# A change to a kernel

A Trainium2 kernel in raw Bass. Each change is traced through the code before it is run; then its result is given, and at the end why.

## The inputs

From the reference program:

~~~python
D_MODEL = 1024
BATCH = 1
SEQ = 256
DEPTH = 2
POOL_GROUPS = 4
POOL_GROUP_DIM = 128
POOL_WIDTH = POOL_GROUPS * POOL_GROUP_DIM
POOL_WINDOWS = (2, 4, 8, 16)
LRU_HEADS = 10
LRU_HEAD_DIM = 128
LRU_WIDTH = LRU_HEADS * LRU_HEAD_DIM
CONV_WIDTH = 4
LRU_C = 8.0
D_FF = 2816
EPS = 1e-6
IN_WIDTH = POOL_WIDTH + 2 * LRU_WIDTH + 2 * D_MODEL
GRID_W = 64
CTX_LEN = 256
N_MIXERS = 2
RMS_EPS = 1e-6
RW_HEAD = 64
RW_WIDTH = D_MODEL
RW_HEADS = RW_WIDTH // RW_HEAD
W_LORA = 64
A_LORA = 64
RW_IN_COLS = 4 * RW_WIDTH + 2 * (W_LORA + A_LORA)
RW_MIX_COLS = 3 * RW_WIDTH + 2 * (W_LORA + A_LORA)
GN_EPS = 64e-5
DA_HEADS = 8
DA_HEAD = 64
DA_VHEAD = 2 * DA_HEAD
DA_QW = DA_HEADS * 2 * DA_HEAD
DA_VW = DA_HEADS * DA_VHEAD
DA_GW = DA_VW
DA_IN_COLS = 2 * DA_QW + DA_VW + DA_GW
SUBLN_EPS = 1e-5
ROPE_THETA = 10000.0
ROPE_FREQS = DA_HEAD // 4
Q_BLOCK = 128
N_A = (DEPTH + 1) // 2
N_B = DEPTH // 2
_drawn_inputs = setup_inputs
def setup_inputs(seed=0):
    out = dict(first_inputs(seed))
    for name, value in second_inputs(seed + 1).items():
        if name != "x":
            out[name + "_2"] = value
    return out
def setup_inputs(seed=0):
    import zlib
    import numpy as np
    out = dict(_drawn_inputs(seed))
    spreads = {}
    factors = {'norm_ffn1': 4.375,
     'norm_mix': 3.768,
     'pool_b': 6.376,
     'conv_b': 3.109,
     'lru_b_a': 8.0,
     'lru_b_x': 8.0,
     'norm_ffn2': 5.512,
     'final_norm': 2.673,
     'norm_g_2': 6.323,
     'rw_w2_2': 64.0,
     'rw_a0_2': 6.805,
     'rw_a2_2': 7.511,
     'rw_ka_2': 2.861,
     'rw_gn_g_2': 64.0,
     'rw_gn_b_2': 64.0,
     'da_qn_2': 64.0,
     'da_kn_2': 64.0,
     'da_lam_2': 5.321,
     'da_subln_2': 64.0,
     'rw_kk_2': 8.0}
    for name, (base, spread) in spreads.items():
        noise = np.random.default_rng([zlib.crc32(name.encode()), seed]).standard_normal(out[name].shape)
        drawn = base * np.exp(spread * noise) if base else spread * noise
        out[name] = jnp.asarray(drawn.astype(out[name].dtype))
    for name, factor in factors.items():
        out[name] = (out[name] * factor).astype(out[name].dtype)
    return out
~~~

## The kernel

This version passes the check below. Parts that the changes do not touch are left out, as marked.

~~~python
import math
import numpy as np
import concourse.bass as bass
from concourse import mybir
F32 = mybir.dt.float32
ALU = mybir.AluOpType
ACT = mybir.ActivationFunctionType
AX_X = mybir.AxisListType.X
P = 128
D = 1024
DC = D // P
T = 256
# ... lines 13 to 22 left out
SLOT_TILES = 16
# ... lines 24 to 32 left out
    at, n = {}, 0
    for name, size in sizes:
        at[name] = n
# ... lines 36 to 39 left out
HEAD = 64
PAIRS = D // (2 * HEAD)
# ... lines 42 to 45 left out
CHUNK = 64
STEPS = T2 // CHUNK
LEVELS = 6
GROUPS = STEPS // 2
TURNS = PAIRS * GROUPS
U_BANKS = ((1, 256), (0, 256))
# ... lines 52 to 62 left out
MOD_CHUNKS = 4
# ... lines 64 to 79 left out
def constants():
# ... lines 81 to 83 left out
    table = {
# ... lines 85 to 87 left out
        "earlier": np.tile(1.0 * (i[:, None] < i[None, :]), (2, 1)),
        "one": np.tile(np.eye(CHUNK), (2, 1)),
        "writes_before": np.tile(np.concatenate([i[:, None] < i[None, :], i[:, None] <= i[None, :]], 1), (2, 1)),
    }
    for level in range(LEVELS):
# ... lines 93 to 97 left out
        else:
            table[f"below{level}"] = np.tile(below | (i[:, None] == i[None, :]), (2, 1))
# ... lines 100 to 123 left out
def quad_plan(slots, pairs_of_unit):
    plan = []
    for i in range(slots):
        units = {}
# ... lines 128 to 139 left out
    def __init__(self, after=None, follow=None, **lanes):
# ... lines 141 to 159 left out
        for one in passed:
# ... lines 161 to 207 left out
        for i, units in enumerate(DOWN_PLAN):
# ... lines 209 to 244 left out
    for i, bank in enumerate((3, 4, 1, 2, 0, 6, 7, 5)):
# ... lines 246 to 252 left out
def second_a_order():
# ... lines 254 to 258 left out
        for bank in UNIT_BANKS:
# ... lines 260 to 264 left out
    left = [o.bank(name) for name in o.in_lane["main"]]
# ... lines 266 to 280 left out
def scan_tiles(q, place):
    pair, g = divmod(q, GROUPS)
    inside, ahead, behind = 0 <= pair < PAIRS, pair + 1 < PAIRS, pair >= 1
# ... lines 284 to 307 left out
    for *name, by in scan_tiles(0, "ahead"):
# ... lines 309 to 464 left out
        self.inverse_begun = [new(f"inverse_begun_{b}") for b in range(2)]
        self.t_full = [new(f"t_full_{b}") for b in range(2)]
        self.t_masked = [new(f"t_masked_{b}") for b in range(2)]
        self.xy_full = [new(f"xy_full_{b}") for b in range(2)]
# ... lines 469 to 478 left out
    def __init__(self, whole, at=0):
        self.whole, self.at = whole, at
        self.size = whole.shape[1]
    def take(self, *shape):
        n = math.prod(shape)
        assert self.at + n <= self.size, (self.at, n, self.size)
        part = self.whole[:, self.at:self.at + n]
        self.at += n
        if len(shape) == 2:
            return part.rearrange("p (a b) -> p a b", a=shape[0])
        if len(shape) == 3:
            return part.rearrange("p (a b c) -> p a b c", a=shape[0], b=shape[1])
        if len(shape) == 4:
            return part.rearrange("p (a b c d) -> p a b c d", a=shape[0], b=shape[1], c=shape[2])
        return part
# ... lines 494 to 502 left out
class PeStream:
    def __init__(self, nc, pe, ring, psum, s):
        self.nc, self.pe, self.ring, self.psum, self.s = nc, pe, ring, psum, s
# ... lines 506 to 516 left out
    def bank(self, name, n=T):
        left = self.order.one_round_before(name)
        if left is not None:
            self.pe.wait_ge(self.s.dve_taken if left[0] == "dve" else self.s.act_taken, left[1])
# ... lines 521 to 546 left out
        mm = self.nc.tensor.matmul(out, self.ring[:, slot % RING, i * P:(i + 1) * P], rhs, start=start, stop=stop)
# ... lines 548 to 554 left out
    def finish(self, slots):
# ... lines 556 to 558 left out
        left = self.to_release + (self.k % SLOT_TILES != 0) + slots - used
        if left:
            self.pe.drain().then_inc(self.s.slot_used, left)
        self.to_release = 0
def build(nc, weights, ada_in, x_in, p1_in, lam_in, const_in, ctx_in, p2_in, c_in, lora_in, lam_vec_in, out):
    s = Semaphores(nc)
    psum = nc.alloc_psum_tensor("psum", [P, BANKS, 512], F32)
# ... lines 566 to 586 left out
    s_state = keep.take(2, HEAD)
# ... lines 588 to 598 left out
    second = Arena(arena, first.at)
# ... lines 600 to 657 left out
    by_pair = on_ring.take(4 * SLOT_TILES * P).rearrange("p (b w d j t) -> p b w d j t", b=2, w=2, d=2, t=2 * CHUNK)
    bk, ar = by_pair[:, :, 0], by_pair[:, :, 1]
    prod = v_part.take(STEPS, CHUNK + 1), second.take(STEPS, CHUNK + 1)
    norm_buf = second.take(T2)
    scan_at = second.at
# ... lines 663 to 669 stand in the diff
    uv = second.take(2, 4, P)
    kv_buf = (second.take(4 * HEAD), second.take(4 * HEAD))
    squares_turned = Arena(arena, second.at).take(6, 4, SQUARE)
    s_decayed = Arena(arena, second.at + 6 * 4 * SQUARE).take(2, HEAD)
# ... lines 674 to 706 left out
    maxima, sums = on_scan.take(2, 2), on_scan.take(2, 2)
# ... lines 708 to 710 left out
        at = lay * NP1 + P1[name] + i
# ... lines 712 to 717 left out
    def chunks(a, d):
        a = a.rearrange("p (s j t) -> p s j t", s=2, t=CHUNK)
# ... lines 720 to 726 left out
    def direction(n, d, eng, tt, ts, link, t_):
# ... lines 728 to 735 left out
        a4, w4, t4 = (chunks(a, 0) for a in (a_, w_of(n)[:, d, :], t_))
        ar_, bk_ = ar[:, b, d, :, :], bk[:, b, d, :, :]
        tt(blocks(ar_[:, :, 0:CHUNK]), kk_, blocks(prod[d][:, :, 0:CHUNK]), ALU.mult)
        tt(blocks(ar_[:, :, CHUNK:]), r_, blocks(prod[d][:, :, 1:]), ALU.mult)
        link(tt(t4, kk_, a4, ALU.mult))
        link(tt(blocks(bk_[:, :, 0:CHUNK]), t4, w4, ALU.mult))
        link(ts(a_, a_, p2_col("ka", n), one_minus_ka[:, n:n + 1], ALU.mult, ALU.add))
        link(tt(t4, k_, a4, ALU.mult))
        done = s.first_backward_ready if eng_is_vector(n, d) else s.pair_ready
        tt(blocks(bk_[:, :, CHUNK:]), t4, w4, ALU.mult).then_inc(done, 1)
        if not eng_is_vector(n, d):
            eng.wait_ge(s.pair_ready, pairs_ready(n, d))
# ... lines 748 to 753 stand in the diff
        @block.sync
        def _(sp):
            for dst, src in ((x, x_in), (p1, p1_in)):
                sp.dma_start(dst, src).then_inc(s.loaded, 16)
# ... lines 758 to 784 left out
            for q in range(TURNS):
# ... lines 786 to 790 left out
                for f in range(P // SQUARE):
                    rows = slice(f * SQUARE, (f + 1) * SQUARE)
# ... lines 793 to 798 left out
                for dst, rows, landed in ((uv[CHUNK:P, b, :, :], slice(4, 6), s.v_landed[b]),
                                          (bk_t[:, b, :, :], slice(0, 4), s.bk_landed[b])):
# ... lines 801 to 814 left out
        def _(pe):
# ... lines 816 to 818 left out
            def modulation(i, sums_):
                pe.wait_ge(s.mod_summed, 2 * (i + 1))
                out_ = st.bank(("mod", i), 2 * MOD_CHUNKS)
                for k in range(2 * MOD_CHUNKS):
                    mm = nc.tensor.matmul(out_[:, k:k + 1], sums_[:, k % 2, k // 2 * P:(k // 2 + 1) * P], mean_of_d[:, 0:1],
# ... lines 824 to 831 left out
            for lay in range(LAYERS):
                xgs = [xg[:, kc, :] for kc in range(DC)]
                def up(ffn, f, i):
# ... lines 835 to 841 left out
                    def block(bank, n, left, kind, right):
                        last = bank.shape[1] // P - 1
                        for pair in range(DC // 2):
                            mm = nc.tensor.matmul(bank[:, n * P:(n + 1) * P], left[:, kind, pair, :], right[:, pair, :],
# ... lines 846 to 877 left out
                def down(ffn, f):
                    out_ = {}
                    for i, units in enumerate(DOWN_PLAN):
# ... lines 881 to 914 left out
                def quad_products(name, plan, n_pairs, halves_, forms_, before):
                    out_ = {}
# ... lines 917 to 981 left out
            head_sums = c_view("same_head")[:, ::HEAD]
            def token_sums(out_, squares_):
                for c in range(4):
                    mm = nc.tensor.matmul(out_[:, 2 * c:2 * c + 2], squares_[:, c * P:(c + 1) * P], head_sums,
# ... lines 986 to 1015 left out
            def rkv_unit(u):
# ... lines 1017 to 1022 left out
                def block(out_, n, left, kind, right, closes):
                    for pair in range(DC // 2):
                        mm = nc.tensor.matmul(out_[:, n * T:(n + 1) * T], left[:, kind, pair, :], right[:, pair, :],
# ... lines 1026 to 1059 left out
            halves = (slice(0, HEAD), slice(HEAD, P))
            mm_ = nc.tensor.matmul
            stack_at = [psum[:, bank, :].rearrange("p (u t) -> p u t", u=4) for bank in STACK_BANKS]
            ps_u = [psum[0:CHUNK, bank, at:at + P].rearrange("p (u t) -> p u t", u=2) for bank, at in U_BANKS]
            ps_z = psum[:, 1, 0:128].rearrange("p (u t) -> p u t", u=2)
            ps_o = psum[:, 0:2, 128:192]
            ps_s = psum[:, 0, 384:512].rearrange("p (u t) -> p u t", u=2)
            def gram_at(par, jj, d, h):
                return gram[:, par, 2 * jj + d, h, :]
            def first_gram(q):
# ... lines 1070 to 1075 left out
                if q >= 2:
                    pe.wait_ge(s.xy_taken[q % 2], level_count(q - 2, LEVELS - 1))
                for u in range(4):
                    jj, d = divmod(u, 2)
# ... lines 1080 to 1087 stand in the diff
                b = pair % 2
                if q >= 1:
                    pe.wait_ge(s.gram_taken, q)
                for u in range(4):
                    jj, d = divmod(u, 2)
                    for h in range(2):
                        keys, both = bk[halves[h], b, d, 2 * g + jj, :], ar[halves[h], b, d, 2 * g + jj, :]
                        mm_(stack_at[h][0:CHUNK, u, CHUNK:], keys[:, 0:CHUNK], both[:, CHUNK:], start=True, stop=True)
                        mm = mm_(stack_at[h][CHUNK:P, u, :], keys[:, CHUNK:], both, start=True, stop=True)
                mm.then_inc(s.stack_full, 1)
            def lower_product(q, level):
                b = q % 2
                if level == 1:
# ... lines 1101 to 1121 stand in the diff
                        mm = mm_(out_[halves[h], c * P:(c + 1) * P], values[:, c, h:h + 1].to_broadcast([P, HEAD]), identity,
                                 start=True, stop=True)
                return mm
            def by_head(out_, left, right):
                for rows in halves:
                    mm = mm_(out_[rows, :], left[rows, rows], right[rows, :], start=True, stop=True)
                return mm
            def low_rank(out_, kind, n, d):
                i, rows = 0 if kind == "w" else 1, halves[d]
                return mm_(out_, lora_w[rows, i, n, :], lora_of[rows, i, d, :], start=True, stop=True)
            def side(q, place):
                for name in scan_tiles(q, place):
                    kind, n = name[0], name[1]
                    name = name[:-1]
                    out_ = st.bank(name, T2)
                    if kind == "kv":
                        pe.wait_ge(s.gram_taken, q + 1)
                        pe.wait_ge(s.v_landed[q % 2], 4 * 16 * (q // 2 + 1))
                        for u in range(4):
                            jj, d = divmod(u, 2)
                            for h in range(2):
                                mm = mm_(out_[halves[h], u * HEAD:(u + 1) * HEAD], gram_at(q % 2, jj, d, h)[HEAD:P, 0:CHUNK],
                                         uv[HEAD:P, q % 2, u, h * HEAD:(h + 1) * HEAD], start=True, stop=True)
                    elif kind == "kk_norm":
                        mm = spread(out_, kk_root[:, n, :, :])
                    elif kind in ("w", "a"):
                        mm = low_rank(out_, *name)
                    elif kind == "o_mean":
                        pe.wait_ge(s.o_summed, n + 1)
                        mm = by_head(out_, mean_of_head, rkv[:, DC + n, :])
                    elif kind == "o_var":
                        pe.wait_ge(s.o_squared, n + 1)
                        token_sums(out_, kk_sq)
                        continue
                    elif kind == "o_norm":
                        pe.wait_ge(s.o_inverse, n + 1)
                        mm = spread(out_, o_root)
                    elif kind == "bonus":
                        pe.wait_ge(s.bonus_in, n + 1)
                        mm = by_head(out_, same_head, tmp2)
                    mm.then_inc(s.bank_full, 1)
            def state_product(k):
                q, jj = divmod(k, 2)
                pair, g = divmod(q, GROUPS)
                pe.wait_ge(s.s_updated, k + 1)
                if k >= 1:
                    pe.wait_ge(s.o_taken, k)
                for d in range(2):
                    for h in range(2):
                        mm = mm_(ps_z[halves[h], d, :], ar[halves[h], pair % 2, d, 2 * g + jj, 0:CHUNK],
                                 s_state[halves[h], d, :], start=True, stop=True)
                mm.then_inc(s.z_full, 1)
            def solve(k):
                q, jj = divmod(k, 2)
                if jj == 0:
                    pe.wait_ge(s.xy_taken[q % 2], level_count(q, LEVELS - 1))
                pe.wait_ge(s.z_taken, k + 1)
                for d in range(2):
                    for h in range(2):
                        mm = mm_(ps_u[h][:, d, :], y_done[halves[h], q % 2, 2 * jj + d, :],
                                 z_buf[halves[h], 0, d * HEAD:(d + 1) * HEAD], start=True, stop=True)
                mm.then_inc(s.u_full, 1)
            def out_and_state(k):
                q, jj = divmod(k, 2)
                pair, g = divmod(q, GROUPS)
                par = q % 2
                pe.wait_ge(s.u_taken, k + 1)
                if jj == 0:
                    pe.wait_ge(s.bk_landed[par], 4 * 16 * (q // 2 + 1))
                for d in range(2):
                    for h in range(2):
                        mm_(ps_o[halves[h], d, :], s_state[halves[h], d, :], ar[halves[h], pair % 2, d, 2 * g + jj, CHUNK:],
                            start=True, stop=False)
                for d in range(2):
                    for h in range(2):
                        mm_(ps_o[halves[h], d, :], uv[:, par, 2 * jj + d, h * HEAD:(h + 1) * HEAD],
                            gram_at(par, jj, d, h)[:, CHUNK:], start=False, stop=True)
                for d in range(2):
                    for h in range(2):
                        cols = slice(h * HEAD, (h + 1) * HEAD)
                        mm = mm_(ps_s[halves[h], d, :], bk_t[:, par, 2 * jj + d, cols], uv[:, par, 2 * jj + d, cols],
# ... lines 1203 to 1216 left out
            lower_product(0, 1)
            last_gate = st.bank(("rw_in", 4 * DC - 1), T2)
            for kc in range(DC):
                if kc == 2:
                    next_inverse(0, 1)
                if kc == 6:
                    lower_product(0, 2)
# ... lines 1224 to 1229 left out
            next_inverse(0, 2)
            st.all_banks_empty(SCAN)
            side(0, "ahead")
            for q in range(TURNS):
# ... lines 1234 to 1269 stand in the diff
            def rw_out(pieces):
                for kc, m in pieces:
                    pe.wait_ge(s.y_ready, kc + 1)
                    mm = sb.piece(psum[:, SECOND_B.bank(("rw_out", m)), :], gate[:, kc, :], kc == 0, False)
# ... lines 1274 to 1279 left out
            pe.wait_ge(s.xy_taken[1], level_count(TURNS - 1, LEVELS - 1))
# ... lines 1281 to 1293 left out
            side(TURNS + 1, "end")
            some(4, pieces)
            side(TURNS + 2, "end")
            some(4, pieces)
            side(TURNS + 3, "middle")
# ... lines 1299 to 1304 left out
            def squares_of(m):
                for c in range(2):
# ... lines 1307 to 1309 left out
                    mm = mm_(mean_squares[c], mean_of_d, sq2[:, m, c * T:(c + 1) * T], start=(m == 0), stop=(m == DC - 1))
# ... lines 1311 to 1319 left out
            def mean_square_of(i):
                pe.wait_ge(s.squared, i + 1)
                n = T2 if ITEMS[i][0] == "k" else T
                mm_(sb.bank(("mean_square", i), n), mean_of_head, squares[:, i % 2, 0:n],
                    start=True, stop=True).then_inc(s.bank_full, 1)
            def turned(i):
# ... lines 1326 to 1328 left out
                mm_(sb.bank(("turned", i)), c_view("rope_turn"), src, start=True, stop=True).then_inc(s.bank_full, 1)
# ... lines 1330 to 1332 left out
            for c in range(2):
                sb.k = at
                for h in range(2):
                    for kc in range(DC):
# ... lines 1337 to 1341 left out
                        mm = mm_(first_banks[h][:, c * T:(c + 1) * T], ring[:, slot % RING, i * P:(i + 1) * P],
# ... lines 1343 to 1355 left out
            def half_of_v(h, half):
                out_ = v_bank[h % 2] if half else sb.bank(("v", h), T2)
                v_bank[h % 2] = out_
                for kc in range(half * 4, half * 4 + 4):
                    mm = sb.piece(out_, h2[:, kc, :], kc == 0, kc == DC - 1)
# ... lines 1361 to 1365 left out
            def turned_v_of(h):
                pe.wait_ge(s.act_taken, SECOND_B.taken(("v", h)))
                out_ = sb.bank(("v_turned", h), T2)
                for c in range(4):
                    mm = nc.tensor.transpose(out_[:, c * P:(c + 1) * P], v_feat[:, h % 2, c * P:(c + 1) * P], identity)
# ... lines 1371 to 1373 left out
            def scores(i):
                h, qb = divmod(i, 2)
                for c in range(2):
                    mm_(sb.bank(("scores", i, c), T2), q_all[halves[c], h, qb * P:(qb + 1) * P], k_all[halves[c], h, :],
                        start=True, stop=True).then_inc(s.bank_full, 1)
            def turned_probs(i):
                pe.wait_ge(s.probs_ready, i + 1)
                out_ = sb.bank(("probs_turned", i), T2)
                for c in range(4):
                    mm = nc.tensor.transpose(out_[:, c * P:(c + 1) * P], probs[:, i % 2, 0, c * P:(c + 1) * P], identity)
                mm.then_inc(s.bank_full, 1)
            def attend(h):
                pe.wait_ge(s.act_taken, SECOND_B.taken(("probs_turned", 2 * h + 1)))
                out_ = sb.bank(("o", h))
                for c in range(4):
                    mm = mm_(out_, v_tok[:, h, c, :], probs_t[:, h % 2, c, :], start=(c == 0), stop=(c == 3))
                mm.then_inc(s.bank_full, 1)
            def sums_of_o(h):
                pe.wait_ge(s.o_squared2, h + 1)
                out_ = sb.bank(("o_sums", h), 2)
                for c in range(2):
                    mm = mm_(out_[:, c:c + 1], squares[:, h % 2, c * P:(c + 1) * P], mean_of_d[:, 0:1], start=True, stop=True)
                mm.then_inc(s.bank_full, 1)
            def scale_of_o(h):
                pe.wait_ge(s.o_scales, 1)
                out_ = sb.bank(("o_scale", h))
                for c in range(2):
                    mm = mm_(out_[:, c * P:(c + 1) * P], o_sums[:, h, c:c + 1].to_broadcast([P, P]), identity,
# ... lines 1402 to 1456 left out
        def _(act):
# ... lines 1458 to 1575 left out
            for u in range(RKV_UNITS):
# ... lines 1577 to 1595 left out
                if u == RKV_UNITS - 1:
                    act.wait_ge(s.mixed, 2)
                    act.wait_ge(s.lora_zeroed, 1)
                    for i in range(2):
                        for d, rows in enumerate((slice(0, HEAD), slice(HEAD, P))):
# ... lines 1601 to 1610 left out
            def exponentials(n, d):
                act.wait_ge(s.decays_summed, 2 * n + d + 1)
                w_ = w_of(n)[:, d, :]
                nc.scalar.activation(prod[d][:, :, 1:], w_.rearrange("p (j t) -> p j t", t=CHUNK), ACT.Exp, scale=-1.0)
                nc.scalar.activation(p_end[:, n % 2, d, :], w_[:, CHUNK - 1::CHUNK], ACT.Exp,
# ... lines 1616 to 1633 left out
                nc.scalar.activation(dst, dst, ACT.Identity, scale=scale, bias=bias).then_inc(s.wa_ready, 1)
            def lay_ones(q):
                b, one = q % 2, c_view("one")
                if q >= 2:
# ... lines 1638 to 1644 stand in the diff
                n = pair + 1
                if 2 <= q + 1 < TURNS:
                    lay_ones(q + 1)
                if g == 2 and pair >= 1:
                    act.wait_ge(s.dve_taken, SCAN.taken(("o_mean", pair - 1)))
                    nc.scalar.activation(kk_sq, rkv[:, DC + pair - 1, :], ACT.Square).then_inc(s.o_squared, 1)
                if g == 3 and pair >= 1:
# ... lines 1652 to 1654 left out
                    nc.scalar.activation(o_root, src, ACT.Sqrt, bias=eps[:, 2:3],
                                         scale=1.0 / HEAD).then_inc(s.act_taken, 1)
            def side_middle(q):
                pair, g = divmod(q, GROUPS)
                if g == 0 and pair + 1 < PAIRS:
                    finish_gates("w", pair + 1)
                if g == 1 and pair + 1 < PAIRS:
                    finish_gates("a", pair + 1)
                    exponentials(pair + 1, 0)
            def side_tail(q):
                pair, g = divmod(q, GROUPS)
                names = scan_tiles(q, "end")
# ... lines 1667 to 1671 left out
            def take_inverse(q, level):
                b = q % 2
                act.wait_ge(s.xy_full[b], level_count(q, level))
                if level < LEVELS - 1:
                    ins = nc.scalar.activation(xy[:, b, :, :, :], ps_xy[b], ACT.Copy)
                else:
                    ins = nc.scalar.activation(y_done[:, b, :, :], ps_xy[b][:, 1, :, :], ACT.Copy)
                ins.then_inc(s.xy_taken[b], 1)
            def take_kv(q):
                src = scan_tile("kv", q)
                nc.scalar.activation(kv_buf[q % 2], src[:, 0:4 * HEAD], ACT.Copy).then_inc(s.act_taken, 1)
            def take_u(k):
                q, jj = divmod(k, 2)
                act.wait_ge(s.u_full, k + 1)
                for h, (bank, at) in enumerate(U_BANKS):
                    ins = nc.scalar.activation(
                        uv[0:CHUNK, q % 2, 2 * jj:2 * jj + 2, h * HEAD:(h + 1) * HEAD],
                        psum[0:CHUNK, bank, at:at + P].rearrange("p (u t) -> p u t", u=2), ACT.Copy)
                ins.then_inc(s.u_taken, 1)
            def take_o(k):
                q, jj = divmod(k, 2)
                pair, g = divmod(q, GROUPS)
                act.wait_ge(s.os_full, k + 1)
                if g == 0 and jj == 0 and pair >= 1:
                    act.wait_ge(s.o_summed, pair)
                at = (2 * g + jj) * CHUNK
                nc.scalar.activation(o_dir[:, :, at:at + CHUNK], psum[:, 0:2, 128:192],
# ... lines 1699 to 1713 left out
            take_inverse(0, 1)
            take_gate(4 * DC - 1)
            take_inverse(0, 2)
            take_gates("w", 1)
            for q in range(TURNS):
                ahead, k = q + 1 < TURNS, 2 * (q - 1)
# ... lines 1720 to 1722 left out
                take_inverse(q, 3)
                if k >= 0:
                    take_o(k)
                side_middle(q)
# ... lines 1727 to 1740 stand in the diff
                take_o(k)
            for q in range(TURNS, TURNS + GROUPS):
                side_head(q)
                side_middle(q)
# ... lines 1745 to 1753 left out
            def root_of(c):
                nc.scalar.activation(norm_buf[:, c * T:(c + 1) * T], tile_b("da_mean_square", c, n=T), ACT.Sqrt,
# ... lines 1756 to 1830 left out
        def _(pool):
# ... lines 1832 to 1834 left out
            for dst, src in ((lam, lam_in[:, 0:LAYERS * LH]), (c_vecs, c_in), (p2, p2_in), (const, const_in),
                             (final_gain, lam_in[:, LAYERS * LH:]), (lam_vec[0:HEAD, :], lam_vec_in)):
# ... lines 1837 to 1938 left out
            for q in range((PAIRS + 1) * GROUPS):
                pair, g = divmod(q, GROUPS)
                n, was = pair + 1, pair - 1
                ahead, behind = n < PAIRS, was >= 0
# ... lines 1943 to 1960 left out
        def _(dve):
# ... lines 1962 to 2035 left out
            for lay in range(LAYERS):
# ... lines 2037 to 2039 left out
                def take(ins, name, wait=True):
                    ins.then_inc(s.dve_taken, 1)
                    if wait:
                        dve.wait_ge(s.dve_taken, FIRST.taken(name))
# ... lines 2044 to 2258 left out
                for i, units in enumerate(LRU_PLAN + OUT_PLAN):
                    if i + SUM_BUFFERS - 1 < MIXER_SUMS:
                        sum_mixer_weights(i + SUM_BUFFERS - 1)
                    for unit, pairs in units:
# ... lines 2263 to 2288 left out
            link(ts(mean_of_head, c_view("same_head"), 1.0 / HEAD, None, ALU.mult))
# ... lines 2290 to 2298 left out
            def mix(i, pad, dst, mu):
# ... lines 2300 to 2302 left out
                t_ = tmp.rearrange("p (s t) -> p s t", s=2)
                link(tt(t_, u[:, :, 0:T], u[:, :, 2:T + 2], ALU.add))
                link(stt(t_, t_, 0.5, here, ALU.mult, ALU.subtract))
                stt(dst, t_, p2_col("mu", mu), here, ALU.mult, ALU.add).then_inc(s.mixed, 1)
# ... lines 2307 to 2310 left out
            for u in range(RKV_UNITS):
# ... lines 2312 to 2324 left out
                else:
                    link(nc.vector.memset(restart, 1.0))
                    link(nc.vector.memset(restart[:, ::CHUNK], 0.0))
# ... lines 2328 to 2333 left out
                tt(second_, streams(p45), y_of_rkv.unsqueeze(1).to_broadcast([P, 2, T]), ALU.subtract).then_inc(s.rkv_in, 1)
# ... lines 2335 to 2345 left out
            for one in prod:
                link(nc.vector.memset(one[:, :, 0:1], 1.0))
# ... lines 2348 to 2365 left out
            def side_middle(q):
                pair, g = divmod(q, GROUPS)
                if g == 0 and pair < PAIRS - 1:
                    dve.wait_ge(s.pair_ready, pairs_ready(pair, 1))
                    scale_keys(pair + 1, SCAN)
                if g == 1 and 0 <= pair < PAIRS:
                    name = ("bonus", pair)
                    take2(SCAN, tt(rkv[:, pair, :], full2(SCAN, name), rkv[:, 2 * DC + pair, :], ALU.mult), name)
                if g == 3 and pair >= 1:
                    name = ("o_norm", pair - 1)
                    o_ = rkv[:, DC + pair - 1, :]
                    ins = stt(o_, o_, p2_col("gn_g", pair - 1), full2(SCAN, name), ALU.mult, ALU.mult)
                    take2(SCAN, ins, name)
# ... lines 2379 to 2387 left out
            def mask(name, n=4):
                return c_view(name).unsqueeze(1).to_broadcast([P, n, CONST[name].shape[1]])
            at = C_AT["below0"]
            assert C_AT["above0"] == at + CHUNK
            pairs0 = const[:, at:at + 2 * CHUNK].bitcast(mybir.dt.int32).rearrange("p (i t) -> p i t", i=2).unsqueeze(2)\
# ... lines 2393 to 2404 stand in the diff
                if g == 0:
                    dve.wait_ge(s.pair_ready, pairs_ready(pair, 1))
                if q >= 1:
                    dve.wait_ge(s.squares_spilled[(q - 1) % 2], 4 * 16 * ((q - 1) // 2 + 1))
                stream, at = g // 2, g % 2 * 2 * CHUNK
                for d in range(2):
# ... lines 2411 to 2414 left out
                    values = (values if d == 0 else values[:, ::-1])[:, at:at + 2 * CHUNK]
# ... lines 2416 to 2419 left out
            def mask_lower(q, level):
                b = q % 2
                dve.wait_ge(s.t_full[b], level_count(q, level))
                tt(t_low[:, b, :, :], ps_t[b], mask(f"below{level}"), ALU.mult).then_inc(s.t_masked[b], 1)
# ... lines 2424 to 2431 left out
            def take_z(k):
                dve.wait_ge(s.z_full, k + 1)
                q, jj = divmod(k, 2)
                if jj == 0:
                    dve.wait_ge(s.act_taken, SCAN.taken(("kv", q)))
                tt(z_buf[:, 0, :], psum[:, 1, 0:P], kv_buf[q % 2][:, jj * P:(jj + 1) * P], ALU.add).then_inc(s.z_taken, 1)
            def update_state(k):
                q, jj = divmod(k, 2)
                pair, g = divmod(q, GROUPS)
                step = 2 * g + jj
# ... lines 2442 to 2447 left out
                for d in range(2):
                    ins = stt(s_state[:, d, :], psum[:, 0, 384 + d * HEAD:384 + (d + 1) * HEAD],
# ... lines 2450 to 2453 left out
            def decay_state(k):
                q, jj = divmod(k, 2)
                pair, g = divmod(q, GROUPS)
                step = 2 * g + jj
# ... lines 2458 to 2466 left out
            mask_lower(0, 1)
            mask_lower(0, 2)
            begin_inverse(1)
# ... lines 2470 to 2496 stand in the diff
            for k in (2 * TURNS - 2, 2 * TURNS - 1):
                take_z(k)
                update_state(k)
            for q in range(TURNS, TURNS + GROUPS):
                side_head(q)
                invert_deviation(q)
                side_middle(q)
# ... lines 2504 to 2508 left out
            tt(lam_cols[0:HEAD, 0:2], lam_vec[0:HEAD, 0::2], lam_vec[0:HEAD, 1::2], ALU.mult).then_inc(s.lam_in, 1)
            def add_gated(m, c):
                part = slice(c * T, (c + 1) * T)
# ... lines 2512 to 2518 left out
            for c in range(2):
                part = slice(c * T, (c + 1) * T)
                dve.wait_ge(s.act_taken, SECOND_B.taken(("da_mean_square", c)))
                link(nc.vector.reciprocal(norm_buf[:, part], norm_buf[:, part]))
                dve.wait_ge(s.gains_ready, 2)
                for m in range(DC):
                    stt(h2[:, m, part], xx[:, m, part], gain[:, 1, m, c:c + 1], norm_buf[:, part], ALU.mult,
# ... lines 2526 to 2585 left out
def kernel(**inputs):
# ... lines 2587 to 2621 left out
    second = [rw_in[4 * DC:], quadruples(rw_in[:3 * DC]), rw_in[3 * DC:4 * DC]]
    second = np.concatenate([t_.reshape(-1, P, P) for t_ in second])
# ... lines 2624 to 2663 left out
~~~

## The check

Each version is built for the chip and then run in the instruction-level simulator with its race detector on. The run must end, and the outputs must be finite and agree with the reference within bounds. A version can fail by a data race, a semaphore race, a deadlock, NaN or inf, wrong values, a read of memory that it has not written, or a refusal by the build. The simulator fills memory that was never written with NaN and refuses most reads of bytes that still belong to an earlier tile. The race detector takes semaphore waits and drains, with what follows from them, as order. Queue order serves between TensorE's matmuls and transposes, except in the row-tile case below; on another engine it does not order a compute instruction's write after an earlier compute instruction's read, whatever the distance. It also counts as data races, when nothing orders them, two engines on one PSUM bank and 32-partition quadrant, reads included; two matmuls from different row tiles of one tiling mode into one bank and quadrant; and two Pool instructions in which different Q7 cores both read or both write the same 16 partitions, the cores being counted from each operand's start partition. A wait on an engine's compute instruction covers its earlier compute instructions. Most reads of SBUF or PSUM bytes last written under another tensor's name are refused, padding included.

## Change 1, to the kernel above

~~~diff
--- before.py
+++ after.py
@@ -663,7 +663,9 @@
     z_buf = second.take(1, P)
     xy = Arena(arena, C_AT["inv_count"]).take(2, 2, 4, CHUNK)
     t_low = second.take(2, 4, CHUNK)
-    lt_all = second.take(2, 4, CHUNK)
+    lt_even = second.take(1, 4, CHUNK)
+    lt_odd = norm_buf.rearrange("p (n u t) -> p n u t", n=2, u=4)
+    lt_held = lt_even[:, 0, :, :], lt_odd[:, 0, :, :], lt_odd[:, 1, :, :]
     y_done = second.take(2, 4, CHUNK)
     shift_at = second.at
     bk_t = second.take(2, 4, P)
@@ -748,6 +750,8 @@
     ps_first = [psum[:, 3 + b, :].rearrange("p (i u t) -> p i u t", i=2, u=4) for b in range(2)]
     ps_t = [psum[:, 3 + b, 0:256].rearrange("p (u t) -> p u t", u=4) for b in range(2)]
     ps_xy = [psum[:, 3 + b, :].rearrange("p (i u t) -> p i u t", i=2, u=4) for b in range(2)]
+    def half_of(q, level, h):
+        return h if q % 2 == 0 else (h + level) % 2
     def level_count(q, level):
         return q // 2 * (LEVELS - 1) + level
     with nc.Block() as block:
@@ -1080,8 +1084,9 @@
                     for h in range(2):
                         alpha = ar[halves[h], b, d, 2 * g + jj, 0:CHUNK]
                         beta = bk[halves[h], b, d, 2 * g + jj, 0:CHUNK]
-                        mm_(ps_first[q % 2][halves[h], 0, u, :], alpha, beta, start=True, stop=True)
-                        mm = mm_(ps_first[q % 2][halves[h], 1, u, :], beta, alpha, start=True, stop=True)
+                        to = halves[half_of(q, 1, h)]
+                        mm_(ps_first[q % 2][to, 0, u, :], alpha, beta, start=True, stop=True)
+                        mm = mm_(ps_first[q % 2][to, 1, u, :], beta, alpha, start=True, stop=True)
                 mm.then_inc(s.first_gram_full, 1)
             def stacked_gram(q):
                 pair, g = divmod(q, GROUPS)
@@ -1101,21 +1106,39 @@
                     pe.wait_ge(s.inverse_begun[b], q // 2 + 1)
                 else:
                     pe.wait_ge(s.xy_taken[b], level_count(q, level - 1))
+                held = b * (2 - level % 2)
                 for u in range(4):
                     for h in range(2):
-                        mm = mm_(ps_t[b][halves[h], u, :], lt_all[halves[h], b, u, :], xy[halves[h], b, 0, u, :],
-                                 start=True, stop=True)
+                        at = halves[half_of(q, level, h)]
+                        mm = mm_(ps_t[b][at, u, :], lt_held[held][at, u, :], xy[at, b, 0, u, :], start=True, stop=True)
                 mm.then_inc(s.t_full[b], 1)
-            def next_inverse(q, level):
+            def inverse_product(q, level, i, u, h):
+                b, at, to = q % 2, halves[half_of(q, level, h)], halves[half_of(q, level + 1, h)]
+                y_, t_ = xy[at, b, 1, u, :], t_low[at, b, u, :]
+                left, right = (t_, y_) if i else (y_, t_)
+                return mm_(ps_xy[b][to, i, u, :], left, right, start=True, stop=True)
+            def next_inverse(q, level, units=range(4)):
                 b = q % 2
-                pe.wait_ge(s.t_masked[b], level_count(q, level))
+                if units[0] == 0:
+                    pe.wait_ge(s.t_masked[b], level_count(q, level))
+                for u in units:
+                    for i in (1, 0) if level < LEVELS - 1 else (1,):
+                        for h in range(2):
+                            mm = inverse_product(q, level, i, u, h)
+                if units[-1] == 3:
+                    mm.then_inc(s.xy_full[b], 1)
+            def next_inverses(q, level, level_ahead):
+                pe.wait_ge(s.t_masked[q % 2], level_count(q, level))
+                pe.wait_ge(s.t_masked[(q + 1) % 2], level_count(q + 1, level_ahead))
                 for u in range(4):
-                    for h in range(2):
-                        y_, t_ = xy[halves[h], b, 1, u, :], t_low[halves[h], b, u, :]
-                        mm = mm_(ps_xy[b][halves[h], 1, u, :], t_, y_, start=True, stop=True)
-                        if level < LEVELS - 1:
-                            mm = mm_(ps_xy[b][halves[h], 0, u, :], y_, t_, start=True, stop=True)
-                mm.then_inc(s.xy_full[b], 1)
+                    for i in (1, 0):
+                        for h in range(2):
+                            if i or level < LEVELS - 1:
+                                mm = inverse_product(q, level, i, u, h)
+                        for h in range(2):
+                            mm_ahead = inverse_product(q + 1, level_ahead, i, u, h)
+                mm.then_inc(s.xy_full[q % 2], 1)
+                mm_ahead.then_inc(s.xy_full[(q + 1) % 2], 1)
             def spread(out_, values):
                 for c in range(4):
                     for h in range(2):
@@ -1234,36 +1257,39 @@
                 ahead, k = q + 1 < TURNS, 2 * (q - 1)
                 if ahead and q >= 1:
                     first_gram(q + 1)
+                lower_product(q, 3)
                 if k >= 0:
                     state_product(k)
-                lower_product(q, 3)
                 stacked_gram(q)
+                next_inverse(q, 3, range(0, 2))
                 if k >= 0:
                     solve(k)
-                next_inverse(q, 3)
+                next_inverse(q, 3, range(2, 4))
+                if ahead:
+                    lower_product(q + 1, 1)
                 if k >= 0:
                     out_and_state(k)
+                lower_product(q, 4)
                 side(q, "middle")
-                lower_product(q, 4)
                 if ahead:
-                    lower_product(q + 1, 1)
-                next_inverse(q, 4)
+                    next_inverses(q, 4, 1)
+                else:
+                    next_inverse(q, 4)
                 if k >= 0:
                     state_product(k + 1)
+                side(q, "kv")
+                lower_product(q, 5)
                 if ahead:
-                    next_inverse(q + 1, 1)
-                lower_product(q, 5)
+                    lower_product(q + 1, 2)
                 if k >= 0:
                     solve(k + 1)
-                side(q, "kv")
+                side(q, "end")
                 if ahead:
-                    lower_product(q + 1, 2)
-                next_inverse(q, 5)
+                    next_inverses(q, 5, 2)
+                else:
+                    next_inverse(q, 5)
                 if k >= 0:
                     out_and_state(k + 1)
-                side(q, "end")
-                if ahead:
-                    next_inverse(q + 1, 2)
             sb = PeStream(nc, pe, ring, psum, s)
             sb.start(SECOND_B)
             sb.weights_from(landed_before, RING_SHIFT)
@@ -1638,7 +1664,8 @@
                     act.wait_ge(s.xy_full[b], level_count(q - 2, LEVELS - 1))
                 nc.scalar.activation(xy[:, b, :, :, :].rearrange("p i u t -> p (i u) t"),
                                      one.unsqueeze(1).to_broadcast([P, 8, CHUNK]), ACT.Copy)
-                nc.scalar.activation(lt_all[:, b, :, :], one.unsqueeze(1).to_broadcast([P, 4, CHUNK]),
+                held = (lt_odd if b else lt_even).rearrange("p n u t -> p (n u) t")
+                nc.scalar.activation(held, one.unsqueeze(1).to_broadcast([P, 4 + 4 * b, CHUNK]),
                                      ACT.Copy).then_inc(s.ones_laid[b], 1)
             def side_head(q):
                 pair, g = divmod(q, GROUPS)
@@ -1727,14 +1754,14 @@
                 take_inverse(q, 4)
                 if ahead:
                     take_inverse(q + 1, 1)
+                take_kv(q)
                 if k >= 0:
                     take_u(k + 1)
-                take_kv(q)
                 take_inverse(q, 5)
+                if ahead:
+                    take_inverse(q + 1, 2)
                 if k >= 0:
                     take_o(k + 1)
-                if ahead:
-                    take_inverse(q + 1, 2)
                 side_tail(q)
             for k in (2 * TURNS - 2, 2 * TURNS - 1):
                 take_u(k)
@@ -2393,12 +2420,17 @@
                 .to_broadcast([P, 2, 4, CHUNK])
             def mask_bits(name, n=4):
                 return c_view(name).bitcast(mybir.dt.int32).unsqueeze(1).to_broadcast([P, n, CONST[name].shape[1]])
+            halves = (slice(0, HEAD), slice(HEAD, P))
             def begin_inverse(q):
                 b = q % 2
                 dve.wait_ge(s.ones_laid[b], q // 2 + 1)
                 dve.wait_ge(s.first_gram_full, q + 1)
                 nc.vector.copy_predicated(xy[:, b, :, :, :], pairs0, ps_first[b])
-                nc.vector.copy_predicated(lt_all[:, b, :, :], mask_bits("earlier"),
+                if b:
+                    for h in range(2):
+                        nc.vector.copy_predicated(lt_held[2][halves[h], :, :], mask_bits("earlier")[halves[h], :, :],
+                                                  ps_first[b][halves[1 - h], 1, :, :])
+                nc.vector.copy_predicated(lt_held[b], mask_bits("earlier"),
                                           ps_first[b][:, 1, :, :]).then_inc(s.inverse_begun[b], 1)
             def turn_squares(q):
                 pair, g = divmod(q, GROUPS)
@@ -2470,27 +2502,28 @@
             for q in range(TURNS):
                 ahead, k = q + 1 < TURNS, 2 * (q - 1)
                 side_head(q)
+                mask_lower(q, 3)
                 if k >= 0:
                     take_z(k)
-                mask_lower(q, 3)
                 invert_deviation(q)
                 if ahead and q >= 1:
                     begin_inverse(q + 1)
+                if ahead:
+                    mask_lower(q + 1, 1)
                 mask_stack(q, 0)
                 mask_stack(q, 1)
                 mask_lower(q, 4)
                 if k >= 0:
                     update_state(k)
-                if ahead:
-                    mask_lower(q + 1, 1)
+                side_middle(q)
                 if k >= 0:
                     take_z(k + 1)
-                side_middle(q)
                 mask_lower(q, 5)
+                if ahead:
+                    mask_lower(q + 1, 2)
                 if q % GROUPS == 0 and q // GROUPS + 1 < PAIRS:
                     sum_decays(q // GROUPS + 1)
                 if ahead:
-                    mask_lower(q + 1, 2)
                     turn_squares(q + 1)
                 if k >= 0:
                     update_state(k + 1)
~~~

### Trace

1. The hunks in order:
 - Arena: `lt_all` (2x4x64 words) becomes `lt_even` (256 words) plus `lt_odd`, a view of `norm_buf`. `lt_held` has three entries. Later takes of `second` start 256 words lower.
 - `half_of(q, level, h)` is added.
 - `first_gram`: the output half becomes `half_of(q, 1, h)`, banks 3 and 4.
 - `lower_product`: operands and output are at `half_of(q, level, h)`, with `lt_held[held]`.
 - `inverse_product`, split `next_inverse`, merged `next_inverses`: `t_masked`, `xy_full`.
 - PE loop: reordered.
 - ACT: `lay_ones` fills `lt_even` or `lt_odd`; `take_kv` and `take_inverse(q + 1, 2)` move earlier.
 - DVE: `begin_inverse` gains two half copies for odd q; the loop is reordered.

2. Shapes. `norm_buf` is `second.take(T2)`. The view n=2, u=4, t=64 needs 512 words, and `T2` is 512 (STEPS 8 times 64, in line with GROUPS 4). `lay_ones` broadcasts to `4 + 4 * b`: 4 blocks for even and 8 for odd, equal to the flattened views. The arena use shrinks, so there is no space question.

3. Does each head's data stay matched for odd q? For h=0, `first_gram` writes half (0+1)%2=1. Level 1 reads half 1, writes `ps_t` half 1 and is masked in place. `inverse_product` reads half 1 and writes half_of(q,2,0)=0. `take_inverse` keeps partitions, so xy holds head 0 in half 0, where level 2 reads it. Level 3 is in half 1, level 4 in half 0, level 5 in half 1, and the output goes to half_of(q,6,0)=0. `solve` reads `y_done[halves[h]...]` as before. For even q the function returns h throughout. This closes.

4. Does `lt_held` follow? `held = b * (2 - level % 2)` gives 0 for even q; for odd q it gives 1 at levels 1, 3, 5 and 2 at levels 2, 4. Entry 1 is copied in place from `ps_first`, so head 0 is in half 1, as levels 1, 3, 5 want. Entry 2 half h comes from PSUM half 1-h, which holds head h; levels 2 and 4 read half h. The "earlier" mask is `np.tile(..., (2, 1))`, and so is the printed `below` branch, so both halves carry one mask. Closed.

5. Is the half-crossing copy legal? The output `lt_held[2][halves[h]]` and mask are in SBUF on the same half, and the data is in PSUM on the other. The Trainium skill's VectorE page compares the start partitions of SBUF inputs for `CopyPredicated`; the mask is the only explicit SBUF input. There is one PSUM tensor input. Starts are 0 and 64 over 64 partitions, and the output is 4-byte SBUF. Its hang condition requires two SBUF tensor inputs in different quadrants, which this copy does not have.

6. Row tiles. With odd q, row half 0 writes column half 1. Within `first_gram` or one inverse product, each bank 4 quadrant gets one row half only. Across phases the row half for a quadrant does change: `first_gram` writes half 1 from rows 0-63, then level 1 writes half 1 from rows 64-127. Is that only queue order? `lower_product` waits `inverse_begun`, incremented by a DVE copy that follows `dve.wait_ge(s.first_gram_full, q + 1)`. Next, the inverse waits `t_masked`, which follows `t_full`; the next lower product waits `xy_taken`, which follows `xy_full`. The next `first_gram` waits `xy_taken` at level 5. Every change of row half has a semaphore chain. In `next_inverses` q and q+1 lie in banks 3 and 4 in one order or the other, so interleaving never puts two row halves in one bank and quadrant.

7. Counts. `next_inverses` increments on `mm` and `mm_ahead`. At level 5 the i=0 pass for q is skipped, so `mm` remains the i=1, u=3, h=1 product, q's last. `mm_ahead` is q+1's last. Split `next_inverse` waits only for units starting at 0 and increments only on the part ending at 3: one increment per level. q=0 makes levels 3, 4, 5 here after the prologue's 1 and 2. For q=31 `ahead` is false and plain calls serve. Both counters stay at q//2*5+level.

8. Refilling. `lay_ones(q + 1)` waits `xy_full` at level_count(q-1, 5), whose products follow the last `lower_product(q-1, 5)` on PE. All reads of xy and both lt views are therefore finished. DVE waits `ones_laid`. The last of the DVE copies increments `inverse_begun` and covers the two half copies before it. `t_low` is rewritten only after a `t_full` that follows its readers.

9. Deadlock, middle trip q=5, k=8. PE: gram(6), L(5,3), SP(8), stack, half of NI(5,3), solve(8), the rest, L(6,1). DVE runs mask(5,3), take_z(8), deviation, begin(6), mask(6,1); begin(6) needs only gram(6) and ACT's `side_head`. take_z(8) needs SP(8), which precedes the solve. L(6,1) needs begin(6), which needs nothing later on PE. Then OS(8), L(5,4) after `take_inverse(5,3)`, which ACT issues before `take_o(8)`. DVE masks the stack, then (5,4), and PE runs the merged inverses with (6,1) already masked. No cycle.

10. Second half: SP(9) needs update_state(8) and take_o(8), both reachable. kv needs `gram_taken` 6, given by `mask_stack(5, ...)`, now ahead. ACT takes (5,4), (6,1), kv, u(9). u(9) needs solve(9), after L(5,5) and L(6,2), which need only (5,4) and (6,1). DVE masks (5,5) and (6,2) before `turn_squares`. The merged level 5 and 2 then has both masks.

11. Can `side(q, "end")`, now before NI(q,5), block? It would if one of its banks awaited `side_tail(q)`, because ACT gets there only after `take_inverse(q, 5)`. Two bank rotations ending in `take_kv(q)` or earlier would be free, and `take_kv` was moved ahead. The tile table and side banks are in left-out lines, so no cycle is shown. `o_mean`: the tail prints it in turn `TURNS + 1`, so it falls at g=1, after the previous trip's `take_o` of the pair's last step. No wait on OS(k+1) of the same trip appears.

12. Moved `take_kv(q)`: it rewrites `kv_buf[q % 2]`, last read by take_z(k-1). ACT's take_u(k-1) in the previous trip waited `u_full`, after PE's wait on `z_taken`. Ordered. z_buf: take_z(k+1) waits `z_full`, which follows solve(k)'s reads.

13. Bank 1: SP(k) writes cols 0-127 and DVE reads them; between SP and solve PE writes banks 3 and 4, stack banks and side banks only. Solve waits `z_taken`. In the second half `side(q, "end")` stands after the solve, on side banks. No new collision is shown.

14. `norm_buf` is the new shared memory. After the scan `root_of` writes it from ACT behind mean squares from PE, themselves behind `xy_taken[1]` for the last turn; the PE reads are over. Before the scan, ACT's last rkv unit waits `mixed` 2, and the mix needs the normalised input. The place of the first `lay_ones(1)` and any use of `norm_buf` inside the scan are left out; nothing printed touches it between.

15. Weighing: the alternation lands on the right half at every level, counts match, and row-half changes are separated by semaphores. The riskiest new access is level 1's `ps_t` write over quadrants written by the other row half; `pe.wait_ge(s.inverse_begun[b], q // 2 + 1)` closes it. Residual risks are hidden use of `norm_buf` and the side bank rotation before NI(q,5). The forecast is a pass.

Verdict before the run: it passes the check (chance of passing: 80 in 100).

### Result

The version passed the check. It also gave the right result on a Trainium2 chip.

## Why change 1 passed

A near version failed with a data race:

~~~text
PsumBankConflict: PSUM bank conflict (core 0): PE WRITE(psum) and the earlier PE WRITE(psum) both use PSUM bank 3, partitions 64-95, and nothing orders them: the earlier instruction is PE instruction #5423 and engine PE is only synchronized with PE instructions through #5406. PSUM collision: two Tensor Engine matmuls from different row tiles (stationary operands at SBUF partitions 0 and 64, tiling mode 64x64) write the same PSUM bank quadrant (partitions 64-127 and 64-127) without ordering. The PE array runs different row tiles of one tiling mode concurrently; on trn2 this is NRT error 1004 (PSUM_COLLISION) at 4 or more fp32 columns per matmul and silently wrong sums at 1-2 columns.
[cut]
~~~

From that version to this one (the hunks that bear on the fault; 10 others are left out):

~~~diff
--- before.py
+++ after.py
@@ -749,4 +751,6 @@
     ps_t = [psum[:, 3 + b, 0:256].rearrange("p (u t) -> p u t", u=4) for b in range(2)]
     ps_xy = [psum[:, 3 + b, :].rearrange("p (i u t) -> p i u t", i=2, u=4) for b in range(2)]
+    def half_of(q, level, h):
+        return h if q % 2 == 0 else (h + level) % 2
     def level_count(q, level):
         return q // 2 * (LEVELS - 1) + level
@@ -1081,6 +1085,7 @@
                         alpha = ar[halves[h], b, d, 2 * g + jj, 0:CHUNK]
                         beta = bk[halves[h], b, d, 2 * g + jj, 0:CHUNK]
-                        mm_(ps_first[q % 2][halves[h], 0, u, :], alpha, beta, start=True, stop=True)
-                        mm = mm_(ps_first[q % 2][halves[1 - h], 1, u, :], beta, alpha, start=True, stop=True)
+                        to = halves[half_of(q, 1, h)]
+                        mm_(ps_first[q % 2][to, 0, u, :], alpha, beta, start=True, stop=True)
+                        mm = mm_(ps_first[q % 2][to, 1, u, :], beta, alpha, start=True, stop=True)
                 mm.then_inc(s.first_gram_full, 1)
             def stacked_gram(q):
@@ -1102,19 +1107,37 @@
                 else:
                     pe.wait_ge(s.xy_taken[b], level_count(q, level - 1))
+                held = b * (2 - level % 2)
                 for u in range(4):
                     for h in range(2):
-                        mm = mm_(ps_t[b][halves[1 - h], u, :], lt_all[halves[h], b, u, :], xy[halves[h], b, 0, u, :],
-                                 start=True, stop=True)
+                        at = halves[half_of(q, level, h)]
+                        mm = mm_(ps_t[b][at, u, :], lt_held[held][at, u, :], xy[at, b, 0, u, :], start=True, stop=True)
                 mm.then_inc(s.t_full[b], 1)
-            def next_inverse(q, level):
+            def inverse_product(q, level, i, u, h):
+                b, at, to = q % 2, halves[half_of(q, level, h)], halves[half_of(q, level + 1, h)]
+                y_, t_ = xy[at, b, 1, u, :], t_low[at, b, u, :]
+                left, right = (t_, y_) if i else (y_, t_)
+                return mm_(ps_xy[b][to, i, u, :], left, right, start=True, stop=True)
+            def next_inverse(q, level, units=range(4)):
                 b = q % 2
-                pe.wait_ge(s.t_masked[b], level_count(q, level))
+                if units[0] == 0:
+                    pe.wait_ge(s.t_masked[b], level_count(q, level))
+                for u in units:
+                    for i in (1, 0) if level < LEVELS - 1 else (1,):
+                        for h in range(2):
+                            mm = inverse_product(q, level, i, u, h)
+                if units[-1] == 3:
+                    mm.then_inc(s.xy_full[b], 1)
+            def next_inverses(q, level, level_ahead):
+                pe.wait_ge(s.t_masked[q % 2], level_count(q, level))
+                pe.wait_ge(s.t_masked[(q + 1) % 2], level_count(q + 1, level_ahead))
                 for u in range(4):
-                    for h in range(2):
-                        y_, t_ = xy[halves[1 - h], b, 1, u, :], t_low[halves[1 - h], b, u, :]
-                        mm = mm_(ps_xy[b][halves[1 - h], 1, u, :], t_, y_, start=True, stop=True)
-                        if level < LEVELS - 1:
-                            mm = mm_(ps_xy[b][halves[h], 0, u, :], y_, t_, start=True, stop=True)
-                mm.then_inc(s.xy_full[b], 1)
+                    for i in (1, 0):
+                        for h in range(2):
+                            if i or level < LEVELS - 1:
+                                mm = inverse_product(q, level, i, u, h)
+                        for h in range(2):
+                            mm_ahead = inverse_product(q + 1, level_ahead, i, u, h)
+                mm.then_inc(s.xy_full[q % 2], 1)
+                mm_ahead.then_inc(s.xy_full[(q + 1) % 2], 1)
             def spread(out_, values):
                 for c in range(4):
~~~

The riskiest place is TensorE output that crosses halves in banks 3 and 4. The rule is in the message: two matmuls from different row tiles of one tiling mode may not write one bank quadrant unordered. The Trainium skill's PSUM page says the same.

In the near version, `first_gram` sent `alpha, beta` to `halves[h]` but `beta, alpha` to `halves[1 - h]`. Partitions 64-127 of one bank thus received row tile 64 and row tile 0 in the same loop. The near `next_inverse` split its two products the same way. Both use bank 3 for even q. The message does not say in which loop its pair stands; both loops hold this fault, and the diff mends both.

This version computes one destination per head, `to = halves[half_of(q, 1, h)]`, for both products. In `inverse_product`, both values of `i` go from `at` to `to`. Each quadrant has one row tile per phase, and in these products even q does not cross at all.

For odd q the row tile of a quadrant changes only between phases. From `first_gram` to level 1, `pe.wait_ge(s.inverse_begun[b], q // 2 + 1)` orders it, since DVE increments that after waiting `first_gram_full`. Later phases go through `t_masked` and `xy_taken`. Interleaved turns use different banks. The kernel before the change kept both products on `halves[h]`. The chip run also gave the right result.

The trace in hindsight. Step 6 decided it: one row half per quadrant in each phase, semaphores between phases. Steps 3, 4 and 7 back it with the half mapping and counts.

Step 6 opens too widely with "With odd q, row half 0 writes column half 1": `lower_product` reads and writes the same `at`; in banks 3 and 4 only `first_gram` and the inverse products cross.

Step 11 says of `o_mean` "the tail prints it in turn `TURNS + 1`": the tail prints only `side(TURNS + 1, "end")`, with no tile name, so g=1 was a guess.

Steps 11, 13 and 14 rested partly on left-out lines: side banks and `norm_buf` use. The pass shows no deadlock from the earlier `side(q, "end")` and no checked clash over `norm_buf`.

To carry over. When matmul outputs are moved to another partition half, list for each PSUM bank quadrant the row tile and tiling mode of every write in the phase, and require a semaphore chain or an explicit drain wherever the row tile changes between writes of one tiling mode.
